# A change to a kernel

A Trainium2 kernel in raw Bass. Each change is traced through the code before it is run; then its result is given, and at the end why.

## The inputs

From the reference program:

~~~python
D_MODEL = 1024
BATCH = 1
SEQ = 1024
DEPTH = 1
CHUNK = 64
POOL_WIDTH = 512
POOL_WINDOWS = (2, 4, 8, 16)
POOL_GROUPS = len(POOL_WINDOWS)
POOL_GROUP_DIM = POOL_WIDTH // POOL_GROUPS
HEAD_DIM = 64
N_Q_HEADS = 8
N_KV_HEADS = 2
GQA_GROUP = N_Q_HEADS // N_KV_HEADS
WINDOW = 128
WINDOW_CHUNKS = WINDOW // CHUNK
ROPE_THETA = 500000.0
ROT_DIM = HEAD_DIM // 4
Q_WIDTH = N_Q_HEADS * HEAD_DIM
KV_WIDTH = N_KV_HEADS * HEAD_DIM
IN_WIDTH = POOL_WIDTH + Q_WIDTH + 2 * KV_WIDTH + 2 * D_MODEL
SPLITS = (POOL_WIDTH,
          POOL_WIDTH + Q_WIDTH,
          POOL_WIDTH + Q_WIDTH + KV_WIDTH,
          POOL_WIDTH + Q_WIDTH + 2 * KV_WIDTH,
          POOL_WIDTH + Q_WIDTH + 2 * KV_WIDTH + D_MODEL)
PEER_HEADS = 8
PEER_QDIM = 256
PEER_HALF = PEER_QDIM // 2
N_KEYS = 128
N_EXPERTS = N_KEYS * N_KEYS
PEER_TOPK = 16
PEER_BLOCK = 128
EPS = 1e-6
kernel_name = "chunk_causal_pool_swa_peer_hybrid"
_drawn_inputs = setup_inputs
def setup_inputs(seed: int = 0) -> dict:
    key = jax.random.key(seed)
    ks = jax.random.split(key, 17)
    f32 = jnp.float32
    n = lambda k, shape: jax.random.normal(k, shape, f32)
    return {
        "x": n(ks[0], (BATCH, SEQ, D_MODEL)),
        "g_mix": 1.0 + 0.02 * n(ks[1], (DEPTH, D_MODEL)),
        "w_in": n(ks[2], (DEPTH, D_MODEL, IN_WIDTH)) * D_MODEL ** -0.5,
        "w_pool_grp": n(ks[3], (DEPTH, POOL_GROUPS, POOL_GROUP_DIM, POOL_GROUP_DIM)) * POOL_GROUP_DIM ** -0.5,
        "pool_scale": 1.0 + 0.02 * n(ks[4], (DEPTH, POOL_WIDTH)),
        "attn_sinks": 0.5 * n(ks[5], (DEPTH, N_Q_HEADS)),
        "w_branch_pool": n(ks[6], (DEPTH, POOL_WIDTH, D_MODEL)) * POOL_WIDTH ** -0.5,
        "w_branch_attn": n(ks[7], (DEPTH, Q_WIDTH, D_MODEL)) * Q_WIDTH ** -0.5,
        "w_out": n(ks[8], (DEPTH, D_MODEL, D_MODEL)) * D_MODEL ** -0.5,
        "g_ffn": 1.0 + 0.02 * n(ks[9], (DEPTH, D_MODEL)),
        "w_peer_q": n(ks[10], (DEPTH, D_MODEL, PEER_HEADS * PEER_QDIM)) * D_MODEL ** -0.5,
        "peer_keys_1": n(ks[11], (DEPTH, N_KEYS, PEER_HALF)) * PEER_HALF ** -0.5,
        "peer_keys_2": n(ks[12], (DEPTH, N_KEYS, PEER_HALF)) * PEER_HALF ** -0.5,
        "expert_down": n(ks[13], (DEPTH, N_EXPERTS, D_MODEL)) * D_MODEL ** -0.5,
        "expert_up": n(ks[14], (DEPTH, N_EXPERTS, D_MODEL)) * PEER_HEADS ** -0.5,
        "g_final": 1.0 + 0.02 * n(ks[15], (D_MODEL,)),
    }
def setup_inputs(seed=0):
    import zlib
    import numpy as np
    out = dict(_drawn_inputs(seed))
    spreads = {}
    factors = {'g_mix': 2.83, 'pool_scale': 9.47, 'attn_sinks': 64.0, 'g_final': 23.536, 'g_ffn': 22.391}
    for name, (base, spread) in spreads.items():
        noise = np.random.default_rng([zlib.crc32(name.encode()), seed]).standard_normal(out[name].shape)
        drawn = base * np.exp(spread * noise) if base else spread * noise
        out[name] = __import__('jax').numpy.asarray(drawn.astype(out[name].dtype))
    for name, factor in factors.items():
        out[name] = (out[name] * factor).astype(out[name].dtype)
    return out
~~~

## The kernel

This version passes the check below. Parts that the changes do not touch are left out, as marked.

~~~python
from contextlib import ExitStack
import concourse.bass as bass
from concourse import mybir
import numpy as np
P = 128
D = 1024
KD = D // P
T = 1024
TG = 512
NG = T // TG
TT = TG // P
NBLK = T // P
# ... lines 13 to 17 left out
CH = 64
# ... lines 19 to 21 left out
TOPK = 16
# ... lines 23 to 25 left out
ND = NBLK - DB
DT = ND * P
LEAD = (TT - DB) * P
DENSE = [*range(TT, NBLK), *range(DB, TT)]
SPLIT = ((0, 2), (2, ND))
# ... lines 31 to 33 left out
NBANK = 8
# ... lines 35 to 37 left out
U32 = mybir.dt.uint32
# ... lines 39 to 49 left out
C_PERM = C_IDENT + P
C_IOTA = C_PERM + P
NCONST = C_IOTA + P
# ... lines 53 to 64 left out
FIRST_LATE = min(LATE.values())
# ... lines 66 to 94 left out
NORMS = [(g, n) for g in range(NG) for n in range(2)]
# ... lines 96 to 98 left out
SCALES = {norm: ("dve", "dve", "act", "both") for norm in NORMS}
# ... lines 100 to 102 left out
    before = sum(len(ROOTS[norm]) for norm in NORMS[:NORMS.index((g, n))])
    return before + [t in of for of in ROOTS[g, n]].index(True) + 1
def scales_until(engine, g, n, t):
    of = [who for norm in NORMS[:NORMS.index((g, n))] for who in SCALES[norm]] + list(SCALES[g, n][:t + 1])
# ... lines 107 to 110 left out
def mixer(nc, io, scr):
    with ExitStack() as ctx:
# ... lines 113 to 124 left out
        def sem(name):
            return ctx.enter_context(nc.semaphore(name))
        banks = [ctx.enter_context(nc.psum_tensor(f"bank{i}", [P, 512], F32)) for i in range(NBANK)]
# ... lines 128 to 132 left out
        const = place("const", [P, NCONST])
# ... lines 134 to 168 left out
        cols = place("cols", [P, 3, DT], F32, at_cols)
# ... lines 170 to 385 left out
        def _(pe):
            pe.sem_inc(job_full, NJ)
            pe.wait_ge(consts_in, 16 * 2)
            for g in range(NG):
# ... lines 390 to 478 left out
                for t in range(TT):
# ... lines 480 to 492 left out
                    for c in range(2):
                        of = slice(c * CH, (c + 1) * CH)
# ... lines 495 to 514 left out
                def out_term(k, t, n):
                    out = begin("xo", t, n) if k == 0 else bank("xo", t, n)
                    ts, ds = slice(t * P, (t + 1) * P), slice(n * 512, (n + 1) * 512)
# ... lines 518 to 586 left out
        def _(act):
            made = [0]
            def tile_high(to):
                while made[0] < min(to, LAST):
# ... lines 591 to 594 left out
                    nc.scalar.activation(whi[:, n % RING], raw[:, n % RING], ACT.Copy).then_inc(w_high, 1)
# ... lines 596 to 598 left out
            def root(g, n, of):
                act.wait_ge(var_ready, roots_until(g, n, of[0]))
# ... lines 601 to 609 left out
            def turned(g, n, ks=range(KD)):
                for k in ks:
# ... lines 612 to 614 left out
                    nc.scalar.activation(hT[:, k, 0:TT], by_tile(bank(*job)[:]), ACT.Copy, scale=gain).then_inc(hT_ready, 1)
                    if n and g == 0:
                        nc.scalar.activation(h32[:, k], bank(*job)[:, TG - LEAD:], ACT.Copy, scale=gain).then_inc(h32_ready, 1)
            def keep_raw(g, i, *job):
# ... lines 619 to 621 left out
                nc.scalar.activation(zr[:, i % 2], bank(*job)[:], ACT.Copy).then_inc(raw_ready, 1)
# ... lines 623 to 639 left out
            nc.scalar.activation(mask[:], mask_in_f32[:], ACT.Copy).then_inc(mask_ready, 1)
            act.wait_ge(zeroed, 1)
            for g in range(NG):
# ... lines 643 to 645 left out
                for j in range(NPOOL):
# ... lines 647 to 649 left out
                    nc.scalar.activation(pT[:, j, PAD:], bank("p", j)[:], ACT.Copy).then_inc(p_ready, 1)
# ... lines 651 to 656 left out
                nc.scalar.activation(vT[:, 0:CH], vT_end[:], ACT.Copy).then_inc(vT_begun, 1)
                nc.scalar.activation(vT[:, CH:], bank("v")[:], ACT.Copy)
                act.wait_ge(vT_begun, g + 1)
                nc.scalar.activation(vT_end[:], bank("v")[:, TG - CH:], ACT.Copy).then_inc(vT_kept, 1)
                after("v")
                for j in range(4):
                    keep_raw(g, 1 + j, "q", j)
                    after("q", j)
                    if j == 0:
                        for c in range(2):
                            wait_job(act, g, "vT", c)
                            nc.scalar.activation(v[:, c].rearrange("p t c -> p (t c)"), bank("vT", c)[:], ACT.Copy).then_inc(v_ready, 1)
# ... lines 669 to 682 left out
                def keep_early(t):
                    wait_job(act, g, *EARLY[t])
                    nc.scalar.activation(sg[:, t // 2, t % 2], bank(*EARLY[t])[:], ACT.Copy).then_inc(early_kept, 1)
# ... lines 686 to 690 left out
                for t in range(TT):
# ... lines 692 to 695 left out
                    nc.scalar.activation(yaT[:, :, t * P:(t + 1) * P],
                                         bank("pv", t)[:].rearrange("p (j c) -> p j c", j=4), ACT.Copy).then_inc(yaT_ready, 1)
# ... lines 698 to 701 left out
                def merge_high(m):
# ... lines 703 to 707 left out
                    nc.scalar.activation(mhi(m), sg[:, m % 2, 0], ACT.Copy).then_inc(m_high, 1)
# ... lines 709 to 740 left out
                def keep_q(n):
# ... lines 742 to 744 left out
                    nc.scalar.activation(qd[:, n % 4], bank("pq", n)[:], ACT.Copy).then_inc(qd_ready, 1)
# ... lines 746 to 748 left out
                for n in range(2 * PH):
# ... lines 750 to 754 left out
                    nc.scalar.activation(s12[n // 4][:, n // 2 % 2, n % 2].rearrange("p t c -> p (t c)"), bank("ss", n)[:],
                                         ACT.Copy).then_inc(ss_ready, 1)
# ... lines 757 to 766 left out
                    if not more and n == 7:
                        act.wait_ge(lead_in, 64)
                        nc.scalar.activation(hT[:, :, TT], x[:, 0].rearrange("p (k n) -> p k n", k=KD),
                                             ACT.Copy).then_inc(lead_high, 1)
# ... lines 771 to 782 left out
            for n in range(0, 3 * DT, 512):
                act.wait_ge(sel_turned, n // 512 + 1)
                size = min(512, 3 * DT - n)
                nc.scalar.activation(flat[:, n:n + size], banks[n // 512][:, 0:size], ACT.Copy).then_inc(sel_kept, 1)
        @block.gpsimd
        def _(pool):
            own, made = [0], [0]
            def link(ins):
                own[0] += 1
                ins.then_inc(pool_own, 1)
                pool.wait_ge(pool_own, own[0])
            def tile_low(to):
                while made[0] < min(to, LAST):
                    n = made[0]
                    pool.wait_ge(w_high, n + 1)
                    nc.gpsimd.tensor_tensor(wlo[:, n % RING], raw[:, n % RING], whi[:, n % RING].bitcast(F32),
                                            ALU.subtract).then_inc(w_low, 1)
                    made[0] += 1
            def pool_mean(g, j):
# ... lines 802 to 809 left out
                link(nc.gpsimd.tensor_tensor(head, head, rope[:, R_CNT + j * PAD:R_CNT + (j + 1) * PAD], ALU.mult))
                link(nc.gpsimd.tensor_scalar(src[:, PAD:], src[:, PAD:], 1.0 / (2 << j), None, ALU.mult))
                nc.gpsimd.tensor_tensor(pooled[:, j], src[:, PAD:], pT[:, j, PAD:], ALU.subtract).then_inc(pooled_ready, 1)
                pool.wait_ge(pooled_ready, g * NPOOL + j + 1)
            def choose(g, hd, i, between=None):
                cols = slice(hd * TOPK, (hd + 1) * TOPK)
                of = hits if g + 1 == NG or hd < FIRST_LATE else hits_late
# ... lines 817 to 819 left out
                hit = of[i][:].rearrange("p (t k) j -> p t k j", t=TT)
                link(nc.gpsimd.tensor_tensor(hit, hit, itopf[:, i].unsqueeze(2)
                                             .to_broadcast([P, TT, TOPK, TOPK]), ALU.mult))
                if between is not None:
                    tile_low(between)
                for n in (8, 4, 2, 1):
                    dst = hit[:, :, :, 0:n] if n > 1 else sel[:, i, :, cols].unsqueeze(3)
                    link(nc.gpsimd.tensor_tensor(dst, hit[:, :, :, 0:n], hit[:, :, :, n:2 * n], ALU.add))
# ... lines 828 to 832 left out
                scaled = of[0][:].rearrange("p n j -> p (n j)")[:, 0:TT * TOPK].rearrange("p (t k) -> p t k", t=TT)
                link(nc.gpsimd.tensor_scalar(scaled, sel[:, 0, :, cols], float(NK), None, ALU.mult))
                link(nc.gpsimd.tensor_tensor(scaled, scaled, sel[:, 1, :, cols], ALU.add))
                nc.gpsimd.tensor_copy(eidx[:, :, cols], scaled).then_inc(chosen, 1)
                pool.wait_ge(chosen, g * PH + hd + 1)
            def keep_choice(g):
                pool.wait_ge(topk_done, g + 1)
                of = slice(g * TT, (g + 1) * TT)
                for name, src in (("sel1", sel[:, 0]), ("sel2", sel[:, 1]), ("eidx", eidx[:]), ("gate", gate[:])):
                    if name != "eidx" or g + 1 < NG:
                        pool.dma_start(scr[name][of].rearrange("t p n -> p t n"), src).then_inc(choice_out, 16)
# ... lines 844 to 847 left out
            nc.gpsimd.tensor_scalar(h[:, 1], x[:, 1], rinv[:, 1:2], None, ALU.mult).then_inc(h_by["pool"], 1)
            for g in range(NG):
# ... lines 850 to 853 left out
                if g:
                    wait_job(pool, g, "p", 0)
                    link(nc.gpsimd.tensor_copy(pT[:, :, 0:PAD], carry[:]))
# ... lines 857 to 886 left out
                if g + 1 == NG:
                    for hd in range(PH):
                        choose(g, hd, 0)
                        tile_low(made[0] + 1)
                        if hd == 2:
                            pool.wait_ge(lead_high, 1)
                            nc.gpsimd.tensor_tensor(*(v.rearrange("p (k n) -> p k n", k=KD) for v in (hlo[:, TT], x[:, 0])),
                                                    hT[:, :, TT].bitcast(F32), ALU.subtract).then_inc(lead_low, 1)
# ... lines 895 to 908 left out
        def _(dve):
            own = [0]
            def link(ins):
                own[0] += 1
                ins.then_inc(dve_own, 1)
                dve.wait_ge(dve_own, own[0])
# ... lines 915 to 919 left out
            def norm_start(g, n, of):
                dve.wait_ge(ssq_ready, roots_until(g, n, of[0]))
                at = slice(of[0], of[-1] + 1)
                nc.vector.tensor_scalar(var[:, at], ssq[:, at], 1.0 / D, EPS, ALU.mult, ALU.add).then_inc(var_ready, 1)
            def norm_end(g, n, of):
                dve.wait_ge(std_ready, roots_until(g, n, of[0]))
                at = slice(of[0], of[-1] + 1)
                link(nc.vector.reciprocal(rinv[:, at], std[:, at]))
                link(nc.vector.tensor_tensor(tmp[:, at], rinv[:, at], rinv[:, at], ALU.mult))
                link(nc.vector.tensor_tensor(tmp[:, at], tmp[:, at], var[:, at], ALU.mult))
                link(nc.vector.tensor_scalar(tmp[:, at], tmp[:, at], -0.5, 1.5, ALU.mult, ALU.add))
                nc.vector.tensor_tensor(rinv[:, at], rinv[:, at], tmp[:, at], ALU.mult).then_inc(rinv_ready, 1)
            def scaled(g, n, t):
                dve.wait_ge(rinv_ready, roots_until(g, n, t))
                ds = part_scaled("dve", g, n, t)
                nc.vector.tensor_scalar(h[:, t, ds], x[:, t, ds], rinv[:, t:t + 1], None, ALU.mult).then_inc(h_by["dve"], 1)
            def turned_low(g, n, k):
# ... lines 937 to 941 left out
                nc.vector.scalar_tensor_tensor(out=hlo[:, 0:TT, k * P:(k + 1) * P], in0=by_tile(bank(*job)[:]), scalar=gain,
                                               in1=hT[:, k, 0:TT].bitcast(F32), op0=ALU.mult, op1=ALU.subtract).then_inc(hT_low, 1)
# ... lines 944 to 957 left out
            def top_keys(g, hd, values, places):
                dve.wait_ge(ss_ready, g * 2 * PH + 2 * hd + 2)
                for ts in ((0, 1), (2, 3)):
                    top16([(s12[hd // 2][:, hd % 2, i, t], smask[:, 2 * (t % 2) + i], values[:, t, i], places[:, i, t])
                           for t in ts for i in range(2)])
            def top_pairs(g, hd, values, places, to, low_parts=None):
                cols = slice(hd * TOPK, (hd + 1) * TOPK)
                a, b = values[:, :, 0], values[:, :, 1]
                last = NCAND - HALF_ROW
                mark(nc.vector.tensor_tensor(cand[:, :, 0:TOPK], a[:, :, 0:1].to_broadcast([P, TT, TOPK]), b, ALU.add))
                mark(nc.vector.tensor_tensor(
                    cand[:, :, TOPK:last].rearrange("p t (i j) -> p t i j", j=HALF_ROW),
                    a[:, :, 1:HALF_ROW].unsqueeze(3).to_broadcast([P, TT, HALF_ROW - 1, HALF_ROW]),
                    b[:, :, 0:HALF_ROW].unsqueeze(2).to_broadcast([P, TT, HALF_ROW - 1, HALF_ROW]), ALU.add))
                mark(nc.vector.tensor_tensor(cand[:, :, last:], a[:, :, HALF_ROW:],
                                             b[:, :, 0:1].to_broadcast([P, TT, HALF_ROW]), ALU.add))
                linked()
                top16([(cand[:, t], cmask[:, t], gate[:, t, cols], ctop[:, t]) for t in range(TT)])
# ... lines 976 to 979 left out
                mark(nc.vector.tensor_scalar(cij[:, 1], ctop[:], HALF_ROW - 1, None, ALU.bitwise_and))
# ... lines 981 to 988 left out
                link(nc.vector.scalar_tensor_tensor(out=is_last, in0=spot[:, 0], scalar=float(NCAND - HALF_ROW), in1=low,
                                                    op0=ALU.is_ge, op1=ALU.mult))
                link(nc.vector.tensor_tensor(low, low, is_last, ALU.subtract))
                mark(nc.vector.tensor_scalar(spot[:, 0], row, 1.0, float(HALF_ROW), ALU.is_equal, ALU.mult))
                linked()
                mark(nc.vector.tensor_tensor(low, low, spot[:, 0], ALU.add))
                link(nc.vector.tensor_scalar(row, row, -1.0, 0.0, ALU.add, ALU.max))
                link(nc.vector.tensor_tensor(row, row, is_last, ALU.add))
                iota = const[:, C_IOTA:C_IOTA + TOPK]
                for i in range(2):
                    nc.vector.tensor_tensor(to[i][:], cijf[:, i].rearrange("p t k -> p (t k)").unsqueeze(2)
                                            .to_broadcast([P, TT * TOPK, TOPK]),
                                            iota.unsqueeze(1).to_broadcast([P, TT * TOPK, TOPK]),
                                            ALU.is_equal).then_inc(hit_ready, 1)
            def last_choice(i):
                hit = hits[i][:].rearrange("p (t k) j -> p t k j", t=TT)
                dve.wait_ge(hit_ready, (NG * PH - 1) * 2 + i + 1)
                link(nc.vector.tensor_tensor(hit, hit, itopf[:, i].unsqueeze(2).to_broadcast([P, TT, TOPK, TOPK]), ALU.mult))
                nc.vector.tensor_reduce(sel[:, i, :, (PH - 1) * TOPK:], hit, AX.X, ALU.add).then_inc(last_chosen, 1)
            def gates_start():
                by_head = gate[:].rearrange("p t (h k) -> p t h k", h=PH)
                link(nc.vector.tensor_copy(gsm[:], by_head[:, :, :, 0]))
                nc.vector.tensor_tensor(by_head, by_head, gsm[:].unsqueeze(3).to_broadcast([P, TT, PH, TOPK]),
                                        ALU.subtract).then_inc(garg_ready, 1)
            def gates_end(g):
                by_head = gate[:].rearrange("p t (h k) -> p t h k", h=PH)
                dve.wait_ge(gexp_ready, g + 1)
                link(nc.vector.tensor_reduce(gsm[:], by_head, AX.X, ALU.add))
                link(nc.vector.reciprocal(gsm[:], gsm[:]))
                nc.vector.tensor_tensor(by_head, by_head, gsm[:].unsqueeze(3).to_broadcast([P, TT, PH, TOPK]),
                                        ALU.mult).then_inc(topk_done, 1)
                dve.wait_ge(topk_done, g + 1)
            for of in ROOTS[0, 0]:
                norm_start(0, 0, of)
                norm_end(0, 0, of)
                for t in of:
# ... lines 1025 to 1029 left out
            for g in range(NG):
# ... lines 1031 to 1036 left out
                for i in range(5):
                    dve.wait_ge(raw_ready, g * 5 + i + 1)
                    mark(nc.vector.tensor_tensor(rot[:, 0], zr[:, i % 2], rope[:, R_COS:R_COS + TG], ALU.mult))
                    wait_job(dve, g, "rot", i)
                    link(nc.vector.tensor_tensor(rot[:, 1], bank("rot", i)[:], rope[:, R_SIN:R_SIN + TG], ALU.mult))
# ... lines 1042 to 1045 left out
                def maxima(t):
# ... lines 1047 to 1053 left out
                    link(nc.vector.scalar_tensor_tensor(out=mx, in0=mx, scalar=HD ** -0.5, in1=sink, op0=ALU.mult, op1=ALU.max))
                    mark(nc.vector.tensor_scalar(negm, mx, -1.0, None, ALU.mult))
                    nc.vector.tensor_tensor(sarg, sink, mx, ALU.subtract).then_inc(m_ready, 1)
                    dve.wait_ge(m_ready, g * TT + t + 1)
                def ya_low(t):
                    dve.wait_ge(yaT_ready, g * TT + t + 1)
                    ts = slice(t * P, (t + 1) * P)
                    nc.vector.tensor_tensor(yalo[:, :, ts], bank("pv", t)[:].rearrange("p (j c) -> p j c", j=4),
                                            yaT[:, :, ts].bitcast(F32), ALU.subtract).then_inc(yaT_low, 1)
                def shares(t):
                    for kv in range(2):
                        of = slice(4 * kv, 4 * kv + 4)
                        dve.wait_ge(exp_ready, g * 9 * TT + 9 * t + 4 * kv + 5)
                        link(nc.vector.tensor_tensor(den[:, of], rs[t % 2][:, of], es[t % 2][:, of], ALU.add))
                        link(nc.vector.reciprocal(den[:, of], den[:, of]))
                        part = pr_of(t, kv)
                        nc.vector.tensor_tensor(part, part, den[:, of].unsqueeze(2).to_broadcast([P, 4, P]),
                                                ALU.mult).then_inc(pr_ready, 1)
# ... lines 1072 to 1074 left out
                for t in range(TT):
# ... lines 1076 to 1082 left out
                    nc.vector.scalar_tensor_tensor(out=yplo[:, t], in0=bank("grp", t)[:],
                                                   scalar=vecs[:, V_PSCALE + t:V_PSCALE + t + 1],
                                                   in1=ypT[:, t].bitcast(F32), op0=ALU.mult, op1=ALU.subtract).then_inc(yp_low, 1)
# ... lines 1086 to 1088 left out
                def merge_low(m):
                    dve.wait_ge(m_high, g * KD + m + 1)
                    nc.vector.tensor_tensor(mlo[:, m], sg[:, m % 2, 0], mhi(m).bitcast(F32), ALU.subtract).then_inc(m_low, 1)
                for m in range(KD):
                    for i, n in enumerate(("bp", "ba")):
                        wait_job(dve, g, n, m)
                        dve.wait_ge(sig_ready, g * 2 * KD + 2 * m + 1 + i)
                        mark(nc.vector.tensor_tensor(sg[:, m % 2, i], bank(n, m)[:], sg[:, m % 2, i], ALU.mult))
# ... lines 1097 to 1138 left out
                if g == 0:
# ... lines 1140 to 1143 left out
                    for b in range(DB):
                        nc.vector.scalar_tensor_tensor(out=x[:, b], in0=x[:, b], scalar=rinv[:, b:b + 1], in1=gffn[:],
                                                       op0=ALU.mult, op1=ALU.mult).then_inc(h2_ready, 1)
# ... lines 1147 to 1152 left out
                    if more and hd >= FIRST_LATE:
                        top_keys(g, hd, vlate[hd - FIRST_LATE], ilate[hd - FIRST_LATE])
                    else:
                        top_keys(g, hd, vtop, itop)
                        if more and hd == 2:
                            dve.wait_ge(h2_ready, DB)
                            norm_end(g + 1, 0, range(TT))
                        last = more and hd == FIRST_LATE - 1
                        top_pairs(g, hd, vtop, itop, hits, g + 1 if last else None)
            gates_start()
            last_choice(0)
            gates_end(NG - 1)
            last_choice(1)
    return {"const": const, "cols": cols, "at_hot": end_choice + 4 * 3 * DT, "gate": gate_all, "hT": hT, "hlo": hlo, "end_h": end_h, "end_choice": end_choice}
TC = 64
NTC = DT // TC
# ... lines 1169 to 1174 stand in the diff
    const, cols = kept["const"], kept["cols"]
    chunk_out, first_out = late["chunk_out"], late["first_out"]
    with ExitStack() as ctx:
# ... lines 1178 to 1189 stand in the diff
        def _(sp):
            late["first_loads"](sp)
            for c in range(NTC):
                sp.wait_ge(quad_kept, QUADS * (c + 1))
                dst = scr["table"][:, :, c].rearrange("q p n -> p q n")
                src = out[:, c % 2].rearrange("p q e t -> p q (e t)")
                if c == NTC - 1:
                    sp.dma_start(dst[:, 0:SOON], src[:, 0:SOON]).then_inc(first_out, 16)
                    dst, src = dst[:, SOON:], src[:, SOON:]
                sp.dma_start(dst, src).then_inc(chunk_out[c % 2], 16)
# ... lines 1200 to 1206 stand in the diff
                    ins = nc.tensor.matmul(banks[u % ROH][:, t * P:(t + 1) * P], hot[:, u % ROH, 1, t],
                                           hot[:, u % ROH, 0, t], start=True, stop=True)
                ins.then_inc(quad_done, 1)
        @block.scalar
        def _(act):
            nc.scalar.activation(iota, const[:, C_IOTA:C_IOTA + P], ACT.Copy).then_inc(iota_ready, 1)
            for u in range(NQUAD):
                c, t = u // QUADS, u % QUADS * 4
                if t == 0 and c >= 2:
                    act.wait_ge(chunk_out[c % 2], 16 * (c // 2))
                if u + SPLIT_AHEAD == NQUAD:
# ... lines 1218 to 1241 stand in the diff
RU = 8
VAR_BEHIND, ROOT_BEHIND, RINV_BEHIND, APPLY_BEHIND = 1, 3, 5, 7
LAST_ROOTS = ((0, 1, 2), (3, 4))
BY_POOL = 3
ROWS = [(kind, b, k) for b in range(DB) for kind in ("dot", "up")
        for k in range(NSEL)]
NROW = len(ROWS)
def row_at(kind, b, k):
    return ROWS.index((kind, b, k))
SHARE = [3 if p + 1 in PRE or p + 1 == NPAIR else 10 if p else 6 for p in range(NPAIR)]
def rows_of_pair(p):
    a, b = (sum(SHARE[:n]) * NROW // sum(SHARE) for n in (p, p + 1))
    return range(a, b)
def parts(rows, shares):
    cut = [len(rows) * sum(shares[:i]) // sum(shares) for i in range(len(shares) + 1)]
    return [rows[a:b] for a, b in zip(cut, cut[1:])]
def places_of_experts(nc, io, scr, kept, ctx):
    taken = [kept["end_h"]]
    def sb(name, shape, dt=F32):
        at = taken[0]
        size = 4
        for n in shape[1:]:
            size *= n
        taken[0] += (size + 31) // 32 * 32
        assert taken[0] <= nc.sbuf_usable_end, taken[0] - nc.sbuf_usable_end
        return nc.alloc_sbuf_tensor_at(name, shape, dt, offset=at)
    def sem(name):
        return ctx.enter_context(nc.semaphore(name))
    late = {}
    late["w"] = sb("w", [P, 2, DT])
    late["act"], late["stat"] = sb("e_act", [P, DB, NSEL]), sb("e_stat", [P, 5, ND + 1])
    by_parity = ("gates", [P, NTC, 2, TC], F32), ("w_hi", [P, 2, DT], F32R), ("w_lo", [P, 2, DT], F32R), (
        "tup_hi", [P, 2, D], F32R), ("tup_lo", [P, 2, D], F32R)
    for name, shape, dt in by_parity:
# ... lines 1276 to 1281 stand in the diff
    for name, shape, dt in by_parity:
        late[name] += [sb(f"{name}1", shape, dt)]
    late["gfin"] = sb("gfin", [P, D])
    assert taken[0] >= late["out_at"] + 4 * 2 * NPAIR * 2 * TC
    for name, shape, dt in (("idx", [P, DB, NSEL], I32), ("gate", [P, DB, NSEL], F32), ("x2", [P, D], F32), ("h2", [P, D], F32),
                            ("tdown", [P, 2, D], F32), ("tup", [P, 2, D], F32), ("y", [P, ND, D], F32)):
        late[name] = sb(f"e_{name}", shape, dt)
    for name in ("idx", "gate", "x2", "h2", "gfin", "y"):
        late[f"{name}_in"] = sem(f"e_{name}_in")
    late["chunk_out"], late["first_out"] = [sem(f"chunk_out{i}") for i in range(2)], sem("first_out")
    for name in ("tdown", "tup"):
        late[f"{name}_in"] = [sem(f"{name}_in{i}") for i in range(2)]
    def first_loads(sp):
        for q in range(2):
            sp.dma_start(late["tdown"][:, q], io["downT"][q]).then_inc(late["tdown_in"][q], 16)
        for q in range(2):
            sp.dma_start(late["tup"][:, q], io["up"][q * P:(q + 1) * P]).then_inc(late["tup_in"][q], 16)
# ... lines 1299 to 1306 left out
def normal(p):
    return p - sum(n < p for n in PRE)
def halves(p, q, half=1):
    return 2 * (2 * p + q) + half + 1
def experts(nc, io, scr, kept, late):
    h2T_hi, h2T_lo = kept["hT"], kept["hlo"]
# ... lines 1313 to 1318 left out
    with ExitStack() as ctx:
        def sem(name):
            return ctx.enter_context(nc.semaphore(name))
        abank = ctx.enter_context(nc.psum_tensor("abank", [P, 2, 512], F32))
        ybank = [ctx.enter_context(nc.psum_tensor(f"ybank{i}", [P, 512], F32)) for i in range(4)]
        acc = ctx.enter_context(nc.psum_tensor("acc", [P, D], F32))
# ... lines 1325 to 1350 left out
        block = ctx.enter_context(nc.Block())
# ... lines 1352 to 1419 left out
        def _(pool):
# ... lines 1421 to 1426 left out
            def down_rest(p, q):
# ... lines 1428 to 1430 left out
                nc.gpsimd.tensor_tensor(tdown_lo[:, q], tdown[:, q], tdown_hi[:, q].bitcast(F32), ALU.subtract).then_inc(down_low, 1)
            def up_rest(p, q):
                pool.wait_ge(up_high, 2 * p + q + 1)
                nc.gpsimd.tensor_tensor(tup_lo[p % 2][:, q], tup[:, q], tup_hi[p % 2][:, q].bitcast(F32),
                                        ALU.subtract).then_inc(up_low, 1)
# ... lines 1436 to 1459 left out
            for t in range(BY_POOL):
# ... lines 1461 to 1463 left out
                nc.gpsimd.tensor_tensor(y[:, t], y[:, t], gfin[:], ALU.mult).then_inc(normed_pool, 1)
        @block.tensor
        def _(pe):
            def down_half(p, q, half):
# ... lines 1468 to 1477 left out
                for k in range(KD):
                    at = slice(k * P, (k + 1) * P)
# ... lines 1480 to 1483 left out
            def up_product(p, t):
# ... lines 1485 to 1487 left out
                r, n, ts = p % 2, ND * p + t, slice(t * P, (t + 1) * P)
                for i in range(2):
                    if n >= 2:
                        pe.wait_ge(y_added, 2 * (n - 2) + i + 1)
                    out, ds = ybank[n % 2 * 2 + i][:], slice(i * 512, (i + 1) * 512)
                    for q in range(2):
                        nc.tensor.matmul(out, w_hi[r][:, q, ts], tup_hi[r][:, q, ds], start=q == 0, stop=False)
                        nc.tensor.matmul(out, w_hi[r][:, q, ts], tup_lo[r][:, q, ds], start=False, stop=False)
                        ins = nc.tensor.matmul(out, w_lo[r][:, q, ts], tup_hi[r][:, q, ds], start=False, stop=q == 1)
# ... lines 1497 to 1509 left out
        def _(act):
            def down_high_of(p, q):
# ... lines 1512 to 1516 left out
                nc.scalar.activation(tdown_hi[:, q], tdown[:, q], ACT.Copy).then_inc(down_high, 1)
            def up_high_of(p, q):
# ... lines 1519 to 1523 left out
                nc.scalar.activation(tup_hi[p % 2][:, q], tup[:, q], ACT.Copy).then_inc(up_high, 1)
            def expert_gelu(p, q, half):
                cols = slice(SPLIT[half][0] * P, SPLIT[half][1] * P)
                src, dst = down_out(half), weight_place(p, q, half)
                if p in PRE:
# ... lines 1529 to 1531 left out
                    src = w[:, q, cols]
# ... lines 1533 to 1535 left out
            def weights_high(p, q, half):
                cols = slice(SPLIT[half][0] * P, SPLIT[half][1] * P)
# ... lines 1538 to 1540 left out
                nc.scalar.activation(w_hi[p % 2][:, q, cols], weight_place(p, q, half), ACT.Copy).then_inc(w_high, 1)
            def keep_h2(b):
# ... lines 1543 to 1545 left out
                nc.scalar.activation(h2_row[:], h2[:], ACT.Copy).then_inc(h2_kept, 1)
# ... lines 1547 to 1549 left out
            def row_events(rows):
                for n in rows:
# ... lines 1552 to 1557 left out
                    for done in range(DB - 1):
                        if n == row_at("up", done, NSEL - 1) + ROOT_BEHIND:
                            root(done, slice(ND, ND + 1))
# ... lines 1561 to 1595 left out
            def scaled(t):
                act.wait_ge(rinv_ready, 1)
                nc.scalar.activation(y[:, t], y[:, t], ACT.Copy, scale=stat[:, 3, t:t + 1]).then_inc(y_scaled, 1)
# ... lines 1599 to 1603 left out
            root(DB - 1, slice(ND, ND + 1))
            squares(1)
            squares(2)
            root(DB, slice(0, len(LAST_ROOTS[0])))
# ... lines 1608 to 1611 left out
            root(DB + 1, slice(3, 5))
        @block.vector
        def _(dve):
            link_count = [0]
            def link(ins):
                link_count[0] += 1
                ins.then_inc(norm_own, 1)
                dve.wait_ge(norm_own, link_count[0])
            def row(n):
# ... lines 1621 to 1623 left out
                if kind == "dot":
                    if k == 0:
                        dve.wait_ge(h2_kept, b + 1)
                    nc.vector.tensor_tensor_reduce(out=src, in0=src, in1=h2_row[:], scale=1.0, scalar=0.0, op0=ALU.mult,
                                                   op1=ALU.add, accum_out=act_of[:, b, k:k + 1]).then_inc(row_used, 1)
                    return
                if k == 0:
# ... lines 1631 to 1633 left out
                    nc.vector.tensor_tensor(act_of[:, b], act_of[:, b], gate_of[:, b], ALU.mult).then_inc(wts_ready, 1)
                    dve.wait_ge(wts_ready, b + 1)
                    nc.vector.tensor_scalar(acc[:], src, act_of[:, b, 0:1], None, ALU.mult).then_inc(row_used, 1)
                else:
                    dve.wait_ge(row_used, n)
                    ins = nc.vector.scalar_tensor_tensor(out=acc[:], in0=src, scalar=act_of[:, b, k:k + 1], in1=acc[:],
                                                         op0=ALU.mult, op1=ALU.add)
# ... lines 1641 to 1658 left out
            def norm_start(at):
                nc.vector.tensor_scalar(stat[:, 1, at], stat[:, 0, at], 1.0 / D, EPS, ALU.mult, ALU.add).then_inc(var_ready, 1)
            def norm_root(c, at):
# ... lines 1662 to 1667 left out
                nc.vector.tensor_tensor(rinv, rinv, tmp, ALU.mult).then_inc(rinv_of[at.start], 1)
            def norm_apply(at, t):
                nc.vector.scalar_tensor_tensor(out=at, in0=at, scalar=stat[:, 3, t:t + 1], in1=gfin[:],
                                               op0=ALU.mult, op1=ALU.mult).then_inc(normed, 1)
# ... lines 1672 to 1681 left out
            def weights(p, q, half):
# ... lines 1683 to 1687 left out
                nc.vector.tensor_tensor(by, by, gates[p % 2][:, a * P // TC:b * P // TC, q], ALU.mult).then_inc(w_ready, 1)
            def weights_rest(p, q, half):
                cols = slice(SPLIT[half][0] * P, SPLIT[half][1] * P)
                dve.wait_ge(w_high, halves(p, q, half))
                nc.vector.tensor_tensor(w_lo[p % 2][:, q, cols], weight_place(p, q, half), w_hi[p % 2][:, q, cols].bitcast(F32),
                                        ALU.subtract).then_inc(w_low, 1)
# ... lines 1694 to 1763 left out
def build(nc, io):
    scr = {n: nc.dram_tensor(f"all_{n}", shape, dt, kind="Internal").ap() for n, shape, dt in (
# ... lines 1766 to 1768 left out
    kept = mixer(nc, io, scr)
    with ExitStack() as ctx:
        late = places_of_experts(nc, io, scr, kept, ctx)
# ... lines 1772 to 1824 left out
def kernel(**inputs):
# ... lines 1826 to 1829 left out
    io = {n: nc.dram_tensor(f"in_{n}", a.shape, F32, kind="ExternalInput").ap() for n, a in arrays.items()}
    io["out"] = nc.dram_tensor("out", (NBLK, P, D), F32, kind="ExternalOutput").ap()
# ... lines 1832 to 1834 left out
~~~

## The check

Each version is built for the chip and then run in the instruction-level simulator with its race detector on. The run must end, and the outputs must be finite and agree with the reference within bounds. A version can fail by a data race, a semaphore race, a deadlock, NaN or inf, wrong values, a read of memory that it has not written, or a refusal by the build. The simulator fills memory that was never written with NaN and refuses most reads of bytes that still belong to an earlier tile. The race detector takes semaphore waits and drains, with what follows from them, as order. Queue order serves between TensorE's matmuls and transposes, except in the row-tile case below; on another engine it does not order a compute instruction's write after an earlier compute instruction's read, whatever the distance. It also counts as data races, when nothing orders them, two engines on one PSUM bank and 32-partition quadrant, reads included; two matmuls from different row tiles of one tiling mode into one bank and quadrant; and two Pool instructions in which different Q7 cores both read or both write the same 16 partitions, the cores being counted from each operand's start partition. A wait on an engine's compute instruction covers its earlier compute instructions. Most reads of SBUF or PSUM bytes last written under another tensor's name are refused, padding included.

## Change 1, to the kernel above

~~~diff
--- before.py
+++ after.py
@@ -1169,6 +1169,15 @@
 QUADS = TC // 4
 SOON = 8
 SPLIT_AHEAD = 16
+HIGHS, LOWS = 16, 8
+QG, QV = 10, 5
+TQ, TV = 4 * QG, 4 * QV
+def by_vector(u):
+    return u % QV == QV - 1
+def of_vector(u):
+    return (u + 1) // QV
+def of_pool(u):
+    return u + 1 - of_vector(u)
 def gate_table(nc, io, scr, kept, late):
     ROH = 4
     NQUAD = NTC * QUADS
@@ -1178,12 +1187,23 @@
         def sem(name):
             return ctx.enter_context(nc.semaphore(name))
         hot = nc.alloc_sbuf_tensor_at("hot", [P, ROH, 2, 4, P], F32, offset=kept["at_hot"])
-        assert kept["at_hot"] + ROH * 2 * 4 * P * 4 <= late["split_at"]
+        at_digits = kept["at_hot"] + ROH * 2 * 4 * P * 4
+        digits = nc.alloc_sbuf_tensor_at("digits", [P, 2, DT], F32, offset=at_digits)
+        assert at_digits + 2 * DT * 4 <= late["split_at"] and NQUAD % QG == 0
+        whole = nc.alloc_sbuf_tensor_at("whole", [P, DT], U32, offset=late["free_at"])
+        high_hot = nc.alloc_sbuf_tensor_at("high_hot", [P, 2, TQ, HIGHS], F32, offset=late["free_at"] + 4 * D)
+        low_hot = nc.alloc_sbuf_tensor_at("low_hot", [P, 2, TQ, LOWS], F32, offset=late["free_at"] + 4 * D + 4 * 2 * TQ * HIGHS)
         out = nc.alloc_sbuf_tensor_at("t_out", [P, 2, NPAIR, 2, TC], F32, offset=late["out_at"])
         banks = [ctx.enter_context(nc.psum_tensor(f"tbank{i}", [P, 512], F32)) for i in range(ROH)]
-        iota = ctx.enter_context(nc.psum_tensor("tiota", [P, P], F32))[:]
+        tiota = ctx.enter_context(nc.psum_tensor("tiota", [P, 512], F32))
+        iota = tiota[:, 0:P]
+        low_raw = tiota[:, P:P + TQ * LOWS].rearrange("p (t b) -> p t b", b=LOWS)
+        thigh = ctx.enter_context(nc.psum_tensor("thigh", [P, 2, QG // QV, 4, HIGHS], F32))
         iota_ready = sem("t_iota_ready")
-        hot_ready, hot_weighed = sem("hot_ready"), sem("hot_weighed")
+        digits_ready, split_ready = sem("digits_ready"), sem("split_ready")
+        low_ready, high_ready = sem("low_ready"), sem("high_ready")
+        first_by_pool, first_by_vector = sem("first_by_pool"), sem("first_by_vector")
+        second_ready = sem("second_ready")
         quad_done, quad_kept = sem("quad_done"), sem("quad_kept")
         block = ctx.enter_context(nc.Block())
         @block.sync
@@ -1200,7 +1220,11 @@
         @block.tensor
         def _(pe):
             for u in range(NQUAD):
-                pe.wait_ge(hot_weighed, u + 1)
+                pe.wait_ge(second_ready, u + 1)
+                if by_vector(u):
+                    pe.wait_ge(first_by_vector, of_vector(u))
+                else:
+                    pe.wait_ge(first_by_pool, of_pool(u))
                 if u >= ROH:
                     pe.wait_ge(quad_kept, u - ROH + 1)
                 for t in range(4):
@@ -1218,24 +1242,76 @@
                     act.wait_ge(late["tdown_in"][0], 16)
                     nc.scalar.activation(late["tdown_hi"][:, 0], late["tdown"][:, 0], ACT.Copy).then_inc(late["down_high"], 1)
                 act.wait_ge(quad_done, u + 1)
-                nc.scalar.activation(out[:, c % 2].rearrange("p q e t -> p t (q e)")[:, t:t + 4],
-                                     banks[u % ROH][:].rearrange("p (t i) -> p t i", t=4), ACT.Copy).then_inc(quad_kept, 1)
+                nc.scalar.activation(out[:, c % 2].rearrange("p q e t -> p (q e) t")[:, :, t:t + 4],
+                                     banks[u % ROH][:].rearrange("p (t i) -> p i t", t=4), ACT.Copy).then_inc(quad_kept, 1)
         @block.vector
         def _(dve):
+            split = [0]
+            def link(ins):
+                split[0] += 1
+                ins.then_inc(split_ready, 1)
+                dve.wait_ge(split_ready, split[0])
+            def digits_of(at):
+                link(nc.vector.tensor_copy(whole[:, at], cols[:, 0, at]))
+                link(nc.vector.tensor_scalar(whole[:, at], whole[:, at], LOWS - 1, None, ALU.bitwise_and))
+                link(nc.vector.tensor_copy(digits[:, 1, at], whole[:, at]))
+                nc.vector.tensor_tensor(digits[:, 0, at], cols[:, 0, at], digits[:, 1, at], ALU.subtract).then_inc(digits_ready, 1)
+            def hots_of_digits(s):
+                def turns(ap):
+                    return ap.rearrange("p (h t) a -> p h t a", t=TV)
+                ts = slice(s * TQ, (s + 1) * TQ)
+                highs = iota[:, 0:P:LOWS].unsqueeze(1).unsqueeze(1)
+                of = turns(digits[:, 0, ts].unsqueeze(2).to_broadcast([P, TQ, HIGHS]))
+                dve.wait_ge(digits_ready, 2 if s else 1)
+                if s:
+                    dve.wait_ge(low_ready, s)
+                if s >= 2:
+                    dve.wait_ge(first_by_pool, of_pool(QG * (s - 1) - 1))
+                    dve.wait_ge(first_by_vector, of_vector(QG * (s - 1) - 1))
+                link(nc.vector.tensor_tensor(low_raw, iota[:, 0:LOWS].unsqueeze(1).to_broadcast([P, TQ, LOWS]),
+                                             digits[:, 1, ts].unsqueeze(2).to_broadcast([P, TQ, LOWS]), ALU.is_equal))
+                nc.vector.tensor_tensor(low_hot[:, s % 2], low_raw, cols[:, 1, ts].unsqueeze(2).to_broadcast([P, TQ, LOWS]),
+                                        ALU.mult).then_inc(low_ready, 1)
+                nc.vector.tensor_tensor(turns(high_hot[:, s % 2])[:, :, 0:TV - 4], highs.to_broadcast([P, QG // QV, TV - 4, HIGHS]),
+                                        of[:, :, 0:TV - 4], ALU.is_equal).then_inc(high_ready, 1)
+                nc.vector.tensor_tensor(thigh[:, s % 2], highs.to_broadcast([P, QG // QV, 4, HIGHS]),
+                                        of[:, :, TV - 4:], ALU.is_equal).then_inc(high_ready, 1)
             dve.wait_ge(iota_ready, 1)
+            digits_of(slice(0, TQ))
+            hots_of_digits(0)
             for u in range(NQUAD):
+                s, t = u // QG, u % QG * 4
+                if u == 2:
+                    digits_of(slice(TQ, DT))
+                if u % QG == QG // 2 and s + 1 < NQUAD // QG:
+                    hots_of_digits(s + 1)
                 if u >= ROH:
                     dve.wait_ge(quad_done, u - ROH + 1)
-                of = cols[:, 0:3:2, 4 * u:4 * u + 4]
-                nc.vector.tensor_tensor(hot[:, u % ROH], iota.unsqueeze(1).unsqueeze(1).to_broadcast([P, 2, 4, P]),
-                                        of.unsqueeze(3).to_broadcast([P, 2, 4, P]), ALU.is_equal).then_inc(hot_ready, 1)
+                of = cols[:, 2, 4 * u:4 * u + 4]
+                nc.vector.tensor_tensor(hot[:, u % ROH, 1], iota.unsqueeze(1).to_broadcast([P, 4, P]),
+                                        of.unsqueeze(2).to_broadcast([P, 4, P]), ALU.is_equal).then_inc(second_ready, 1)
+                if by_vector(u):
+                    dve.wait_ge(low_ready, s + 1)
+                    dve.wait_ge(high_ready, 2 * s + 2)
+                    nc.vector.tensor_tensor(hot[:, u % ROH, 0].rearrange("p t (a b) -> p t a b", b=LOWS),
+                                            thigh[:, s % 2, u % QG // QV].unsqueeze(3).to_broadcast([P, 4, HIGHS, LOWS]),
+                                            low_hot[:, s % 2, t:t + 4].unsqueeze(2).to_broadcast([P, 4, HIGHS, LOWS]),
+                                            ALU.mult).then_inc(first_by_vector, 1)
         @block.gpsimd
         def _(pool):
             for u in range(NQUAD):
-                pool.wait_ge(hot_ready, u + 1)
-                of = cols[:, 1, 4 * u:4 * u + 4]
-                nc.gpsimd.tensor_tensor(hot[:, u % ROH, 0], hot[:, u % ROH, 0], of.unsqueeze(2).to_broadcast([P, 4, P]),
-                                        ALU.mult).then_inc(hot_weighed, 1)
+                s, t = u // QG, u % QG * 4
+                if by_vector(u):
+                    continue
+                pool.wait_ge(low_ready, s + 1)
+                pool.wait_ge(high_ready, 2 * s + 1)
+                if u >= ROH:
+                    pool.wait_ge(quad_done, u - ROH + 1)
+                nc.gpsimd.tensor_tensor(hot[:, u % ROH, 0].rearrange("p t (a b) -> p t a b", b=LOWS),
+                                        low_hot[:, s % 2, t:t + 4].unsqueeze(2).to_broadcast([P, 4, HIGHS, LOWS]),
+                                        high_hot[:, s % 2, t:t + 4].unsqueeze(3).to_broadcast([P, 4, HIGHS, LOWS]),
+                                        ALU.mult).then_inc(first_by_pool, 1)
+            pool.wait_ge(first_by_pool, of_pool(NQUAD - 1))
             pool.wait_ge(late["down_high"], 1)
             nc.gpsimd.tensor_tensor(late["tdown_lo"][:, 0], late["tdown"][:, 0], late["tdown_hi"][:, 0].bitcast(F32),
                                     ALU.subtract).then_inc(late["down_low"], 1)
@@ -1276,6 +1352,7 @@
         late[name] = [sb(f"{name}0", shape, dt)]
     late["split_at"] = taken[0]
     late["tdown_hi"], late["tdown_lo"] = sb("tdown_hi", [P, 2, D], F32R), sb("tdown_lo", [P, 2, D], F32R)
+    late["free_at"] = late["split_at"] + 4 * D
     late["down_high"], late["down_low"] = sem("down_high"), sem("down_low")
     late["out_at"] = taken[0]
     late["up"] = sb("up", [P, RU, D])
~~~

### Trace

1. The diff, hunk by hunk.
   - Constants: HIGHS 16, LOWS 8, QG 10, QV 5, TQ 40, TV 20, and the counters `by_vector`, `of_vector`, `of_pool`.
   - Allocations: `digits` after `hot`; `whole`, `high_hot` and `low_hot` from `free_at`; `tiota` grows to 512 columns and holds `low_raw`; a PSUM tensor `thigh` is added. `hot_ready` and `hot_weighed` give way to seven semaphores.
   - PE: waits `second_ready` and one of `first_by_vector` or `first_by_pool`.
   - ACT: the copy out of a bank runs in the order (i, t).
   - DVE: builds digits, small one-hot tables, `hot[..., 1]`, and every fifth `hot[..., 0]`.
   - Pool: builds the other `hot[..., 0]`, then a new wait before `tdown_lo`.
   - `free_at = split_at + 4 * D`.

2. Sizes. `LAST_ROOTS` names five blocks, so ND is 5 (DB 3) and DT is 640. NTC is 10, QUADS 16, NQUAD 160. 160 % 10 is 0, giving 16 stages of 40 columns. The vector quads are u = 4, 9, ..., 159 (32 of them), and Pool has 128.

3. Do the SBUF places collide? `tdown_hi` takes 8192 bytes from split_at and `tdown_lo` the next 8192. `free_at` is `tdown_hi[:, 1]`, and `whole` takes 2560 of its 4096 bytes. `high_hot` starts at split_at+8192, which is `tdown_lo[:, 0]`, and takes 2*40*16*4 = 5120. `low_hot` takes 2560 more, for 7680 of 8192. `out_at` lies after that. ACT's early write of `tdown_hi[:, 0]` covers split_at to +4096, so it misses all of them.

4. Pool's last instruction writes `tdown_lo[:, 0]`, the first 4096 bytes of `high_hot`. Only Pool reads `high_hot`. `pool.wait_ge(first_by_pool, of_pool(NQUAD - 1))` waits for 160-32 = 128, all of its products. The last DVE write there is stage 15's, the 31st `high_ready`, and Pool waited `2 * s + 1` = 31. DVE's u=159 still reads `low_hot`, but that begins 5120 bytes in, inside `tdown_lo[:, 1]`, which this write leaves alone.

5. `digits` lies past `hot` (16384 bytes) and takes 5120. From `end_h` to split_at the late tensors sum to about 38.5 KB with NSEL taken as 128; `end_choice` relative to `end_h` is left out, so the assert's margin cannot be formed. Nothing printed in this block loads into the tensors below split_at: `first_loads` shows `tdown` and `tup`, both placed higher. The rest of that function is left out.

6. PSUM. Four banks, `tiota` at 2 KiB, and `thigh` at 2*2*4*16*4 = 1024 bytes make six banks at most. `low_raw` spans columns 128 to 447 of 512. Is there a cross-engine bank conflict? ACT writes iota once, and `dve.wait_ge(iota_ready, 1)` precedes every DVE use; afterwards only DVE touches `tiota` and `thigh`. Pool's operands are all SBUF. Each DVE instruction has at most one PSUM tensor input (iota with `digits` or with `cols`, `low_raw` with `cols`, `thigh` with `low_hot`), and every PSUM output is fp32, so the Trainium skill's PSUM rules on inputs and on 4-byte writes hold.

7. Values. `whole` is the integer key, `& 7` gives the low digit, and `digits[:, 0]` is key minus low, a multiple of 8. `highs` is iota 0, 8, ..., 120, so equality marks the high digit. The product at place a*8+b is cols[1] exactly where the key stands, which is the old weighed one-hot; `hot[..., 1]` still comes from cols[2]. Uint32 `bitwise_and` has a printed sibling in `cij`.

8. Shapes. `high_hot[:, s%2]` viewed as [P, 2, 20, 16] and cut to 0:16 matches `highs.to_broadcast([P, 2, 16, 16])`. Pool reads t in 0..15 and 20..35, exactly the written part. Vector quads have u%10 = 4 or 9, t = 16 or 36, and read `thigh` half 0 or 1, written from `of[:, :, 16:]`. No unwritten column is read.

9. DVE order, first trips. Each step of `digits_of` is linked to the next, and the last one increments `digits_ready`, awaited before use. In stage 0 `low_raw` is linked before `low_hot` reads it. At u=2 the columns 40:640 of `whole` and `digits` are fresh bytes. At u=4, waits for `low_ready` 1 and `high_ready` 2 precede the reads, and `quad_done` 1 frees slot 0. At u=5, stage 1 waits `digits_ready` 2 and `low_ready` 1; the latter ends stage 0's read of `low_raw` before it is rewritten.

10. Middle trip: stage 2 at u=15 rewrites side 0. It waits `first_by_pool` of_pool(9) = 8 and `first_by_vector` 2. Those are all readers of stage 0: Pool's of `high_hot` and `low_hot`, DVE's of `thigh` and `low_hot`. `low_ready` 2 covers the earlier DVE writes as well. The general form names u = 10(s-1)-1, the end of stage s-2, so the two-sided buffers close. Last call: u=145 builds stage 15, waiting on u=139, the end of stage 13.

11. `hot` slots. Could a writer on a different engine overwrite the previous one early? Pool's u=8 takes slot 0 after DVE's u=4; it waits `quad_done` 5, and PE's quad 4 waited `first_by_vector` 1. DVE's u=4 after Pool's u=0 is ordered by quad 0 likewise. PE's u=5 asks of_pool(5) = 5, and Pool's list 0, 1, 2, 3, 5 makes that its fifth.

12. Deadlock? At u=15 DVE needs Pool through u=8, which needs `quad_done` 5, hence DVE's work through u=4, already issued. Pool's u=10 needs `high_ready` 3, made at DVE's u=5. ACT's chunk waits hang on stores that follow `quad_kept`. There is no cycle. Every new semaphore has one incrementing engine.

13. ACT's copy: source [P, 128, 4] and destination (q e) with stride 64 and t:t+4 pair the same elements as before. The `quad_kept` waits and ACT's `quad_done` wait are unchanged.

14. Weighing it: the riskiest new access is Pool writing `tdown_lo[:, 0]` over `high_hot`, closed by the wait for 128 products. The reuse of `thigh` and `low_hot` is closed by the s >= 2 waits. What remains open is only the unformed space assert and name clashes in unseen lines. The forecast is that the version passes.

Verdict before the run: it passes the check (chance of passing: 88 in 100).

### Result

The version passed the check. It also gave the right result on a Trainium2 chip.

## Why change 1 passed

A near version was refused by the build:

~~~text
AssertionError: tensor_tensor on nc.gpsimd: is_equal with in0 dt.float32, in1 dt.float32 and out dt.float32 has no Pool-engine datapath: with a floating-point out the Pool engine runs only pow, or add, subtract and mult on floating-point inputs (neuron-cc: NCC_IBIR766 "the Pool engine only supports pow/add/subtract/mult for float TensorTensor", or NCC_IXCG966 / NCC_IXCG083 when in0 is a 32- or 64-bit integer); use nc.vector.tensor_tensor
  line 1898, in kernel: build(nc, io)
  line 1838, in build: gate_table(nc, io, scr, kept, late)
  line 1293, in gate_table: @block.gpsimd
  line 1302, in _: nc.gpsimd.tensor_tensor(hot[:, u % ROH, 1], numbers.unsqueeze(1).to_broadcast([P, 4, P]),
~~~

From that version to this one (the hunks that bear on the fault; 3 others are left out):

~~~diff
--- before.py
+++ after.py
@@ -1191,7 +1190,8 @@
         at_digits = kept["at_hot"] + ROH * 2 * 4 * P * 4
         digits = nc.alloc_sbuf_tensor_at("digits", [P, 2, DT], F32, offset=at_digits)
-        assert at_digits + 2 * DT * 4 <= late["split_at"]
-        whole = nc.alloc_sbuf_tensor_at("whole", [P, DT], U32, offset=late["free_at"][0])
-        low_hot = nc.alloc_sbuf_tensor_at("low_hot", [P, 2, TQ, LOWS], F32, offset=late["free_at"][1])
+        assert at_digits + 2 * DT * 4 <= late["split_at"] and NQUAD % QG == 0
+        whole = nc.alloc_sbuf_tensor_at("whole", [P, DT], U32, offset=late["free_at"])
+        high_hot = nc.alloc_sbuf_tensor_at("high_hot", [P, 2, TQ, HIGHS], F32, offset=late["free_at"] + 4 * D)
+        low_hot = nc.alloc_sbuf_tensor_at("low_hot", [P, 2, TQ, LOWS], F32, offset=late["free_at"] + 4 * D + 4 * 2 * TQ * HIGHS)
         out = nc.alloc_sbuf_tensor_at("t_out", [P, 2, NPAIR, 2, TC], F32, offset=late["out_at"])
         banks = [ctx.enter_context(nc.psum_tensor(f"tbank{i}", [P, 512], F32)) for i in range(ROH)]
@@ -1199,9 +1199,10 @@
         iota = tiota[:, 0:P]
         low_raw = tiota[:, P:P + TQ * LOWS].rearrange("p (t b) -> p t b", b=LOWS)
-        high_hot = [ctx.enter_context(nc.psum_tensor(f"thigh{i}", [P, TQ * HIGHS], F32)) for i in range(2)]
+        thigh = ctx.enter_context(nc.psum_tensor("thigh", [P, 2, QG // QV, 4, HIGHS], F32))
         iota_ready = sem("t_iota_ready")
-        digits_ready, split_ready, low_ready = sem("digits_ready"), sem("split_ready"), sem("low_ready")
-        first_ready = sem("first_ready")
-        second_by_pool, second_by_vector = sem("second_by_pool"), sem("second_by_vector")
+        digits_ready, split_ready = sem("digits_ready"), sem("split_ready")
+        low_ready, high_ready = sem("low_ready"), sem("high_ready")
+        first_by_pool, first_by_vector = sem("first_by_pool"), sem("first_by_vector")
+        second_ready = sem("second_ready")
         quad_done, quad_kept = sem("quad_done"), sem("quad_kept")
         block = ctx.enter_context(nc.Block())
@@ -1257,17 +1258,23 @@
                 nc.vector.tensor_tensor(digits[:, 0, at], cols[:, 0, at], digits[:, 1, at], ALU.subtract).then_inc(digits_ready, 1)
             def hots_of_digits(s):
+                def turns(ap):
+                    return ap.rearrange("p (h t) a -> p h t a", t=TV)
                 ts = slice(s * TQ, (s + 1) * TQ)
+                highs = iota[:, 0:P:LOWS].unsqueeze(1).unsqueeze(1)
+                of = turns(digits[:, 0, ts].unsqueeze(2).to_broadcast([P, TQ, HIGHS]))
                 dve.wait_ge(digits_ready, 2 if s else 1)
-                if s >= 2:
-                    dve.wait_ge(first_ready, QG * (s - 1))
                 if s:
                     dve.wait_ge(low_ready, s)
+                if s >= 2:
+                    dve.wait_ge(first_by_pool, of_pool(QG * (s - 1) - 1))
+                    dve.wait_ge(first_by_vector, of_vector(QG * (s - 1) - 1))
                 link(nc.vector.tensor_tensor(low_raw, iota[:, 0:LOWS].unsqueeze(1).to_broadcast([P, TQ, LOWS]),
                                              digits[:, 1, ts].unsqueeze(2).to_broadcast([P, TQ, LOWS]), ALU.is_equal))
                 nc.vector.tensor_tensor(low_hot[:, s % 2], low_raw, cols[:, 1, ts].unsqueeze(2).to_broadcast([P, TQ, LOWS]),
                                         ALU.mult).then_inc(low_ready, 1)
-                link(nc.vector.tensor_tensor(high_hot[s % 2][:].rearrange("p (t a) -> p t a", a=HIGHS),
-                                             iota[:, 0:P:SPAN].unsqueeze(1).to_broadcast([P, TQ, HIGHS]),
-                                             digits[:, 0, ts].unsqueeze(2).to_broadcast([P, TQ, HIGHS]), ALU.is_equal))
+                nc.vector.tensor_tensor(turns(high_hot[:, s % 2])[:, :, 0:TV - 4], highs.to_broadcast([P, QG // QV, TV - 4, HIGHS]),
+                                        of[:, :, 0:TV - 4], ALU.is_equal).then_inc(high_ready, 1)
+                nc.vector.tensor_tensor(thigh[:, s % 2], highs.to_broadcast([P, QG // QV, 4, HIGHS]),
+                                        of[:, :, TV - 4:], ALU.is_equal).then_inc(high_ready, 1)
             dve.wait_ge(iota_ready, 1)
             digits_of(slice(0, TQ))
@@ -1281,25 +1288,29 @@
                 if u >= ROH:
                     dve.wait_ge(quad_done, u - ROH + 1)
-                dve.wait_ge(low_ready, s + 1)
-                high = high_hot[s % 2][:].rearrange("p (t a) -> p t a", a=HIGHS)[:, t:t + 4]
-                nc.vector.tensor_tensor(hot[:, u % ROH, 0].rearrange("p t (a b) -> p t a b", b=LOWS),
-                                        high.unsqueeze(3).to_broadcast([P, 4, HIGHS, LOWS]),
-                                        low_hot[:, s % 2, t:t + 4].unsqueeze(2).to_broadcast([P, 4, HIGHS, LOWS]),
-                                        ALU.mult).then_inc(first_ready, 1)
+                of = cols[:, 2, 4 * u:4 * u + 4]
+                nc.vector.tensor_tensor(hot[:, u % ROH, 1], iota.unsqueeze(1).to_broadcast([P, 4, P]),
+                                        of.unsqueeze(2).to_broadcast([P, 4, P]), ALU.is_equal).then_inc(second_ready, 1)
                 if by_vector(u):
-                    of = cols[:, 2, 4 * u:4 * u + 4]
-                    nc.vector.tensor_tensor(hot[:, u % ROH, 1], iota.unsqueeze(1).to_broadcast([P, 4, P]),
-                                            of.unsqueeze(2).to_broadcast([P, 4, P]), ALU.is_equal).then_inc(second_by_vector, 1)
+                    dve.wait_ge(low_ready, s + 1)
+                    dve.wait_ge(high_ready, 2 * s + 2)
+                    nc.vector.tensor_tensor(hot[:, u % ROH, 0].rearrange("p t (a b) -> p t a b", b=LOWS),
+                                            thigh[:, s % 2, u % QG // QV].unsqueeze(3).to_broadcast([P, 4, HIGHS, LOWS]),
+                                            low_hot[:, s % 2, t:t + 4].unsqueeze(2).to_broadcast([P, 4, HIGHS, LOWS]),
+                                            ALU.mult).then_inc(first_by_vector, 1)
         @block.gpsimd
         def _(pool):
-            numbers = const[:, C_IOTA:C_IOTA + P]
             for u in range(NQUAD):
+                s, t = u // QG, u % QG * 4
                 if by_vector(u):
                     continue
+                pool.wait_ge(low_ready, s + 1)
+                pool.wait_ge(high_ready, 2 * s + 1)
                 if u >= ROH:
                     pool.wait_ge(quad_done, u - ROH + 1)
-                of = cols[:, 2, 4 * u:4 * u + 4]
-                nc.gpsimd.tensor_tensor(hot[:, u % ROH, 1], numbers.unsqueeze(1).to_broadcast([P, 4, P]),
-                                        of.unsqueeze(2).to_broadcast([P, 4, P]), ALU.is_equal).then_inc(second_by_pool, 1)
+                nc.gpsimd.tensor_tensor(hot[:, u % ROH, 0].rearrange("p t (a b) -> p t a b", b=LOWS),
+                                        low_hot[:, s % 2, t:t + 4].unsqueeze(2).to_broadcast([P, 4, HIGHS, LOWS]),
+                                        high_hot[:, s % 2, t:t + 4].unsqueeze(3).to_broadcast([P, 4, HIGHS, LOWS]),
+                                        ALU.mult).then_inc(first_by_pool, 1)
+            pool.wait_ge(first_by_pool, of_pool(NQUAD - 1))
             pool.wait_ge(late["down_high"], 1)
             nc.gpsimd.tensor_tensor(late["tdown_lo"][:, 0], late["tdown"][:, 0], late["tdown_hi"][:, 0].bitcast(F32),
~~~

The riskiest spot is what Pool is asked to compute. The message states the rule: with a floating-point output, Pool's `tensor_tensor` runs only pow, or add, subtract and mult on floating-point inputs. The near version gave Pool the comparison, `numbers.unsqueeze(1).to_broadcast([P, 4, P])` against `cols[:, 2, ...]` with `ALU.is_equal` into float32 `hot[:, u % ROH, 1]`, and the build refused that instruction.

This version leaves every comparison on Vector: `hot[:, u % ROH, 1]` is made by `nc.vector.tensor_tensor(... ALU.is_equal).then_inc(second_ready, 1)`. In the loop over quads Pool gets only the product of two float32 tables, `ALU.mult).then_inc(first_by_pool, 1)`.

The swap needs a second condition, from the GPSIMD and PSUM skill pages: Pool cannot touch PSUM. In the near version `high_hot` was a list of PSUM tensors, read by Vector. Here the part that Pool multiplies is SBUF, `nc.alloc_sbuf_tensor_at("high_hot", ...)`, and only Vector reads the PSUM `thigh`. Pool on a PSUM `high_hot` was not run. The SBUF place overlaps `tdown_lo[:, 0]`, which Pool writes only after `pool.wait_ge(first_by_pool, of_pool(NQUAD - 1))`, a count of 128, all its products.

The trace in hindsight. The forecast was right. Steps 4, 6, 8, 10 and 11 decided it: recounted, 128 Pool products and 32 Vector ones, the 31st `high_ready` for the last write to `high_hot`, columns 0 to 15 and 20 to 35 read by Pool, and of_pool(9) = 8.

One check is missing. Step 6 says "Pool's operands are all SBUF" but no step asks whether Pool may run the operation, `ALU.mult` on float32, and that is where the near version failed.

The result settles step 14's doubts: the assert on `late["split_at"]` held and no name clashed. Step 5 rested partly on left-out lines of `first_loads` and on NSEL taken as 128.

To carry over. When elementwise work moves between Vector and Pool, check both the operation with its dtypes (a float32 output on Pool's `tensor_tensor` allows mult but not `is_equal`) and that every operand Pool gets lies in SBUF.
